# A change to a kernel

A Trainium2 kernel in raw Bass for eight cores. Each change is traced through the code before it is run; then its result is given, and at the end why.

## The inputs

From the reference program:

~~~python
D_MODEL = 1024
BATCH = 2
SEQ = 16384
DEPTH = 2
DEC_BATCH = 8
DEC_SEQ = 16
PAST_LEN = 1024
CHUNK = 64
WINDOW = 128
N_WIN_CHUNKS = WINDOW // CHUNK
HEAD_DIM = 64
N_Q_HEADS = 8
N_KV_HEADS = 2
GROUP = N_Q_HEADS // N_KV_HEADS
ATTN_WIDTH = N_Q_HEADS * HEAD_DIM
KV_WIDTH = N_KV_HEADS * HEAD_DIM
POOL_WINDOWS = (2, 4, 8, 16)
N_POOL_GROUPS = 4
POOL_WIDTH = 512
POOL_GROUP_DIM = POOL_WIDTH // N_POOL_GROUPS
POOL_MAXW = max(POOL_WINDOWS)
POOL_HIST = POOL_MAXW - 1
N_BRANCHES = 2
IN_WIDTH = ATTN_WIDTH + 2 * KV_WIDTH + POOL_WIDTH + N_BRANCHES * D_MODEL
D_FF = 2816
CONV_WIDTH = 3
CONV_HIST = CONV_WIDTH - 1
EPS = 1e-6
NEG_INF = -1e30
kernel_name = "hybrid_streaming_swa_pool_convffn_step"
def setup_inputs(seed: int = 0) -> dict:
    key = jax.random.key(seed)
    ks = jax.random.split(key, 24)
    def nrm(k, shape, scale):
        return jax.random.normal(k, shape, jnp.float32) * scale
    return {
        'x_prompt': nrm(ks[0], (BATCH, SEQ, D_MODEL), 1.0),
        'x_sample': nrm(ks[1], (DEC_BATCH, DEC_SEQ, D_MODEL), 1.0),
        'cache_k': nrm(ks[2], (DEPTH, DEC_BATCH, WINDOW, N_KV_HEADS, HEAD_DIM), 1.0),
        'cache_v': nrm(ks[3], (DEPTH, DEC_BATCH, WINDOW, N_KV_HEADS, HEAD_DIM), 1.0),
        'state_pool': nrm(ks[4], (DEPTH, DEC_BATCH, POOL_HIST, POOL_WIDTH), 1.0),
        'state_conv': nrm(ks[5], (DEPTH, DEC_BATCH, CONV_HIST, 2 * D_FF), 1.0),
        'norm_mix': 1.0 + nrm(ks[6], (DEPTH, D_MODEL), 0.05),
        'w_in': nrm(ks[7], (DEPTH, D_MODEL, IN_WIDTH), D_MODEL ** -0.5),
        'q_norm': 1.0 + nrm(ks[8], (DEPTH, HEAD_DIM), 0.05),
        'k_norm': 1.0 + nrm(ks[9], (DEPTH, HEAD_DIM), 0.05),
        'sinks': nrm(ks[10], (DEPTH, N_Q_HEADS), 1.0),
        'w_pool': nrm(ks[11], (DEPTH, N_POOL_GROUPS, POOL_GROUP_DIM, POOL_GROUP_DIM), POOL_GROUP_DIM ** -0.5),
        'pool_scale': 1.0 + nrm(ks[12], (DEPTH, POOL_WIDTH), 0.05),
        'w_br_attn': nrm(ks[13], (DEPTH, ATTN_WIDTH, D_MODEL), ATTN_WIDTH ** -0.5),
        'w_br_pool': nrm(ks[14], (DEPTH, POOL_WIDTH, D_MODEL), POOL_WIDTH ** -0.5),
        'gate_bias': nrm(ks[15], (DEPTH, N_BRANCHES, D_MODEL), 0.01),
        'w_out': nrm(ks[16], (DEPTH, D_MODEL, D_MODEL), D_MODEL ** -0.5),
        'norm_ffn': 1.0 + nrm(ks[17], (DEPTH, D_MODEL), 0.05),
        'w_up': nrm(ks[18], (DEPTH, D_MODEL, 2 * D_FF), D_MODEL ** -0.5),
        'conv_w': nrm(ks[19], (DEPTH, CONV_WIDTH, 2 * D_FF), CONV_WIDTH ** -0.5),
        'conv_b': nrm(ks[20], (DEPTH, 2 * D_FF), 0.01),
        'w_down': nrm(ks[21], (DEPTH, D_FF, D_MODEL), D_FF ** -0.5),
    }
~~~

## The kernel

This version passes the check below. Parts that the changes do not touch are left out, as marked.

~~~python
from contextlib import ExitStack
import numpy as np
import concourse.bass as bass
import concourse.mybir as mybir
from concourse.bass_utils import run_bass_kernel_spmd
F32 = mybir.dt.float32
BF16 = mybir.dt.bfloat16
ACTF = mybir.ActivationFunctionType
ALU = mybir.AluOpType
NCORES = 8
D = 1024
KT = 8
OWN = 4096
HALO = 384
TS = 16
TP = HALO + OWN
TT = TP + TS
EPS = 1e-6
DFF = 2816
NCH = 44
NJ = 22
PVL = 222
NXS = 4
NFG = 9
FW = 480
N0 = HALO + TS
NE = 194 + TS
MIX_UNITS = [("kv", 2048), ("q", 4096), ("pin", 4096), ("eg0", 4096), ("eg1", 4096), ("eg2", 4096), ("eg3", 4096),
             ("bra", 4096), ("brp", 4096), ("out0", 4096), ("out1", 4096)]
FFN_UNITS = [(f"up{f}", 4096) for f in range(11)] + [(f"dn{u}", 4096 if u < 5 else 2048) for u in range(6)]
UNITS = MIX_UNITS + FFN_UNITS
SIZE = dict(UNITS)
NU = len(UNITS)
UIDX = {n: i for i, (n, _) in enumerate(UNITS)}
OFF_G = [0, 8]
OFF_GB = 16
OFF_PS = 32
OFF_CW = [36, 80, 124]
OFF_CB = 168
OFF_GQ = 212
OFF_GK = 213
OFF_SK = 214
class Banks:
    def __init__(self, n=8):
        self.n = n
        self.clock = 0
        self.rel = {b: b - n for b in range(n)}
        self.busy = set()
        self.old = {}
    def get(self):
        b = min((b for b in range(self.n) if b not in self.busy), key=lambda x: self.rel[x])
        self.busy.add(b)
        return b
    def pair(self):
        c = [b for b in range(0, self.n, 2) if b not in self.busy and b + 1 not in self.busy]
        if not c:
            c = [b for b in range(self.n - 1) if b not in self.busy and b + 1 not in self.busy]
        b = min(c, key=lambda x: max(self.rel[x], self.rel[x + 1]))
        self.busy |= {b, b + 1}
        return b
    def put(self, *bs):
        for b in bs:
            self.clock += 1
            self.busy.discard(b)
            self.rel[b] = self.clock
# ... lines 66 to 75 left out
    g.l, g.i, g.k, g.own, g.last, g.par = l, 0, f"{l}m0", False, False, 0
    g.N, g.PE, g.samp = N0, HALO, HALO
    g.C0 = 190 if l == 0 else 254
# ... lines 79 to 87 left out
        g.l, g.i, g.k, g.own, g.last, g.par = l, i, f"{l}m{i}", True, i == 8, i % 2
        g.N = g.PE = 384 if l == 1 and i == 1 else 512
        g.C0, g.lead0, g.samp = 0, 0, None
# ... lines 91 to 98 left out
    first = 192 if l == 0 else HALO
# ... lines 100 to 123 left out
    def __init__(self):
        self.n = 0
        self.ends = {}
    def take(self, ended_by, slot=None):
        if slot is None:
            slot = self.n % NXS
            self.n += 1
        prev = self.ends.get(slot)
        self.ends[slot] = (f"xs{slot}", ended_by) if ended_by[0] == "st" else ("dve_xn", ended_by)
        return slot, prev
def order_of_work(mg, fg, nm):
    sl = Slots()
    out = []
    add = out.append
    ncast = [0]
    def cast():
        if ncast[0] < len(CASTS):
            add(("cast", ncast[0]))
            ncast[0] += 1
    def load(J, p, slot=None):
        J.slot[p], prev = sl.take((J.k, 2 * p + 1), slot)
        add(("load", J, p, prev))
    def rload(g, p, slot=None):
        g.slot[p], prev = sl.take(("st", g.k, p), slot)
        add(("rload", g, p, prev))
    def loads(J):
        for p in range(4):
            load(J, p)
    def scales(J):
        add(("root", J))
        for p in range(4):
            add(("scale", J, p))
    def projections(G, pooled=True):
        vs = [("v", G, t) for t in list(range(len(G.tiles))) + (["s"] if G.samp else [])]
        def p(j):
            return [("pin", G, j), ("win", G, j)] if pooled else []
        def d(j):
            return [("dT", G, j)] if pooled else []
        def q(c):
            return [("qk", G, c), ("sq", G, c)]
        return [q("k") + ([] if pooled else vs), p(3) + q(0) + [("rms", G, "k")], p(2) + q(1) + [("rms", G, 0)], p(1) + q(2) + [("rms", G, 1)] + d(3),
                q(3) + [("rms", G, 2)] + p(0), (vs[:2] if pooled else []) + [("rms", G, 3)] + (vs[2:] if pooled else []), d(2) + d(1) + d(0)
                + ([("pins", G)] if G.samp else []) + [("state", G)]]
    def att(G):
        n = len(G.att)
        steps = [[] for _ in range(2 * n + 1)]
        for a in range(n):
            steps[2 * a].append(("S", G, a))
            steps[2 * a + 1].append(("PV", G, a))
            steps[2 * a + 2].insert(0, ("T", G, a))
        return steps
    def att_close(*Gs):
        A = [(G, a) for G in Gs for a in range(len(G.att))]
        steps = []
        for i in range(len(A) + 2):
            steps.append(([("T",) + A[i - 2]] if 0 <= i - 2 < len(A) else []) + ([("PV",) + A[i - 1]] if 0 <= i - 1 < len(A) else [])
                         + ([("S",) + A[i]] if i < len(A) else []))
        return steps
    def mixer(l, i, steps):
        G, last = mg[l][i], i == 8
        job = nm[l, "f", 0] if last else nm[l, "m", i + 2] if 1 <= i <= 6 else None
        steps = list(steps)
# ... lines 186 to 222 left out
    def ffn_up(l, g, mid):
        for j in range(NJ):
            add(("up", g, j, 0))
            add(("up", g, j, 1))
            if j > 0:
                add(("gelu", g, j - 1))
            mid(j)
        add(("gelu", g, NJ - 1))
        if g.last or g.samp:
            add(("cstate", g))
# ... lines 233 to 248 left out
    def head():
        G0, G1, G2 = mg[0][0:3]
        n0, n1, n2 = (nm[0, "m", i] for i in range(3))
        for p in range(4):
            add(("x2k", n0, p))
        scales(n0)
        out.extend([("qk", G0, "k"), ("sq", G0, "k")])
        out.extend([("v", G0, t) for t in (0, 1, 2, "s")])
        add(("rms", G0, "k"))
        for p in range(4):
            add(("x2k", n1, p))
        scales(n1)
        add(("xe", G0))
        out.extend([("qk", G1, "k"), ("sq", G1, "k"), ("v", G1, 0), ("v", G1, 1), ("rms", G1, "k"), ("v", G1, 2), ("v", G1, 3)])
        for p in range(4):
            load(n2, p)
        for j in (3, 2, 1, 0):
            out.extend([("pin", G0, j), ("win", G0, j)])
        add(("dT", G0, 3))
        for j in (3, 2, 1, 0):
            if j:
                add(("dT", G0, j - 1))
                out.extend([("pin", G1, j), ("win", G1, j)])
            add(("stat", n2, 3 - j))
        out.extend([("pins", G0), ("state", G0), ("fold2", n2), ("wpt", 0)])
        Q = [(G, c) for c in range(4) for G in (G0, G1)]
        for n in range(10):
            if n < 8:
                out.extend([("qk",) + Q[n], ("sq",) + Q[n]])
            if n >= 2:
                add(("rms",) + Q[n - 2])
            if n == 0:
                add(("fold3", n2))
            if n == 2:
                scales(n2)
            if n % 2 and n < 8:
                add(("dT", G1, 3 - n // 2))
            if n == 1:
                out.extend([("pin", G1, 0), ("win", G1, 0)])
        steps = att_close(G0, G1)
        *parts, rest = projections(G2)
        for part in parts:
            out.extend(part)
            if steps:
                out.extend(steps.pop(0))
        for g in range(4):
            add(("fold", 0, g))
        out.extend(rest)
        return steps
    def change():
        g = fg[0][8]
        G0, G1, G2 = mg[1][0:3]
        n0, n1, n2 = (nm[1, "m", i] for i in range(3))
# ... lines 302 to 347 left out
        steps = att_close(G0, G1)
# ... lines 349 to 414 left out
CASTS = [(0, n) for n, _ in FFN_UNITS] + [(1, n) for n, _ in UNITS]
BASE = 16512
END = 229344
def build(marks, final):
    nc = bass.Bass("TRN2", target_bir_lowering=False)
    def din(name, shape, dt=F32):
        return nc.dram_tensor(name, list(shape), dt, kind="ExternalInput").ap()
    def dout(name, shape, dt=F32):
        return nc.dram_tensor(name, list(shape), dt, kind="ExternalOutput").ap()
    xT = din("xT", [KT, 128, TT])
    x0p = din("x0p", [4, 128, 2, N0])
    wun = din("wun", [2 * NU, 128, 4096])
    wpt_d = din("wpt", [2, 128, 512])
    pvec = din("pvec", [128, 2 * PVL])
    expA_d = din("expA", [128, 8, 128])
    expB_d = din("expB", [128, 8, 128])
# ... lines 431 to 448 left out
    xm = [nc.dram_tensor(f"xm{l}", [KT, 128, TT], F32, kind="Internal").ap() for l in range(2)]
    x1 = nc.dram_tensor("x1", [KT, 128, TT], F32, kind="Internal").ap()
    wb = nc.dram_tensor("wb", [2 * NU, 128, 4096], BF16, kind="Internal").ap()
    with ExitStack() as es:
        off = {}
        def tile(name, shape, dt, at_):
            n = (int(np.prod(shape[1:])) * (4 if dt == F32 else 2) + 31) // 32 * 32
            off[name] = (at_, at_ + n)
            assert at_ + n <= END, name
            return nc.alloc_sbuf_tensor_at(name, list(shape), dt, offset=at_)
        top = [BASE]
        def sb(name, shape, dt):
            t = tile(name, shape, dt, top[0])
            top[0] = off[name][1]
            return t
# ... lines 464 to 480 left out
        sqx = [sb(f"sqx{i}", [128, 512], F32) for i in range(3)]
        xn0 = sb("xn0", [128, KT, 512], BF16)
        U0 = top[0]
        wt = {}
        def mixw(n):
            wt[n] = sb("w_" + n, [128, SIZE[n]], BF16)
# ... lines 487 to 492 left out
        expAB = [sb(f"exp{i}", [128, 8, 128], F32) for i in range(2)]
        PT = [sb(f"PT{i}", [128, 2, 1024], BF16) for i in range(2)]
        pinb = [sb(f"pinb{i}", [128, 528], F32) for i in range(3)]
        win = [sb(f"win{i}", [128, 528], F32) for i in range(2)]
# ... lines 497 to 499 left out
        wpt = sb("wpt_s", [128, 512], BF16)
# ... lines 501 to 531 left out
        M = off["mixT"][0]
        onesf = tile("onesf", [128, 128], F32, off["aT0"][0])
        srt = [tile(f"srt{i}", [128, 512], F32, off[f"tg0{i}"][0]) for i in range(2)]
        sq = [tile(f"sq{i}", [128, 512], BF16, off[f"tg1{i}"][0]) for i in range(2)]
        wraw = tile("wraw", [128, 512], F32, off["atok0"][0])
        xst = [tile("xst0", [128, KT, N0], F32, M + 8192 - KT * N0 * 4), tile("xst1", [128, KT, 512], F32, off["w_out0"][0])]
        mixE = tile("mixE", [128, KT, NE], BF16, M)
        xE = tile("xE", [128, KT, NE], BF16, M + 8192 - 2 * KT * NE)
        q1 = [tile("q1a", [128, 4, 512], BF16, off["w_out1"][0]), tile("q1b", [128, 4, 384], BF16, off["xE"][0] - 3072)]
        xs += [tile(f"xsl{4 + i}", [128, 2, 512], F32, off["w_eg0"][0] + 4096 * i) for i in range(2)]
        top[0] = U0
        for n, sz in FFN_UNITS[:11]:
            wt[n] = sb("w_" + n, [128, sz], BF16)
# ... lines 545 to 551 left out
        psb = es.enter_context(nc.psum_tensor("psb", [128, 8, 512], F32))
        def pvc(l, o, n=1):
            return pv[:, l * PVL + o: l * PVL + o + n]
        def wv(n, k):
            return wt[n][:, 0:SIZE[n]].rearrange("p (k c) -> p k c", k=k)
        mg = [mixer_groups(l) for l in range(2)]
        fg = [ffn_groups(l) for l in range(2)]
        xn, aT, dT = [xn0, xn1], [aT0, aT1], [dT0, dT1]
# ... lines 560 to 591 left out
        for l in range(2):
            for g in mg[l]:
                J = nm[l, "m", g.i] = Norm()
# ... lines 595 to 597 left out
            for g in fg[l]:
                J = nm[l, "f", g.i] = Norm()
# ... lines 600 to 602 left out
        for (l, kind, i), J in nm.items():
            J.src = ("xT" if l == 0 else "x1") if kind == "m" else f"xm{l}"
            J.A, J.B = min(s[0] for s in J.segs), max(s[1] for s in J.segs)
            J.slot = {}
            J.adds = "dve" if J.k == "0m2" else "pool"
        AG = order_of_work(mg, fg, nm)
        dram = {"xT": xT, "x1": x1, "xm0": xm[0], "xm1": xm[1]}
        def stored_by(src, t, n):
            if src == "xT":
                return []
            gs, segs = (mg[int(src[2])], "rsegs") if src[1] == "m" else (fg[0], "osegs")
            return [g for g in gs for (a, b, u) in (g.rsegs if segs == "rsegs" else g.osegs) if u < t + n and t < u + b - a]
        def rows(x, p, t, n):
            return x[2 * p:2 * p + 2, :, t:t + n].rearrange("k p t -> p k t")
        sems, value, bank = {}, {}, {}
        def sem(name):
            if name not in sems:
                sems[name] = es.enter_context(nc.semaphore(name))
            return sems[name]
        def up(name, key, n=1):
            value[name] = value.get(name, 0) + n
            marks[name, key] = value[name]
            return sem(name), n
        def at(name, key):
            assert not final or (name, key) in marks, (name, key)
            return sem(name), marks.get((name, key), 0)
        sq_turn = {it[1:]: i for i, it in enumerate([it for it in AG if it[0] == "sq"])}
        sq_at = list(sq_turn)
        pin_turn = {it[1:]: i for i, it in enumerate([it for it in AG if it[0] == "pin"])}
        pin_at = list(pin_turn)
        att_turn = {it[1:]: i for i, it in enumerate([it for it in AG if it[0] == "S"])}
        mix_turn = {it[1:]: i for i, it in enumerate([it for it in AG if it[0] == "E"])}
        mix_at = list(mix_turn)
        G0_, GL = mg[0][0], mg[0][8]
        def span_of(G, c):
            return 0 if c == "k" else G.C0
        def flat(G):
            return G.i < 3
        PB = Banks()
        def pe(e):
            def take(key, *ended):
                b = PB.get()
                bank[key] = b
                old = PB.old.get(b)
                PB.old[b] = ended
                return b, old
            e.wait_ge(*at("dve_const", 0))
            for it in AG:
                k, G = it[0], it[1]
                if k == "x2k":
                    J, p = it[1:]
                    if p == 0:
                        b, old = take(("n", J.k), "dve_xn", (J.k, 7))
                        if old:
                            e.wait_ge(*at(*old))
                    b = bank["n", J.k]
                    for h in range(2):
                        kk = 2 * p + h
                        e.wait_ge(*at("dve_x2" if h else "act_x2", (J.k, kk)))
                        e.matmul(out=psb[:, b, J.A:J.B], lhsT=onesf[:, :], rhs=sqx[kk % 3][:, J.A:J.B],
                                 start=kk == 0, stop=kk == 7).then_inc(*up("pe_x2", (J.k, kk)))
                elif k == "root" and G.keep is None:
                    b, old = take(("n", G.k), "dve_xn", (G.k, 7))
                    if old:
# ... lines 667 to 672 left out
                elif k == "qk":
# ... lines 674 to 676 left out
                    b, old = take(("qk", G.k, c), "dve_qk", (G.k, c))
                    if old:
                        e.wait_ge(*at(*old))
                    if G.first and c in ("k", 0):
                        e.wait_ge(*at(f"w{G.l}_{n}", G.l))
                    if G.i == 0 and c == 0:
                        e.wait_ge(*at("dve_xe", G.k))
                    X, O = (G.X, 0) if c == "k" else (G.eX, G.off)
                    for kk in range(KT):
                        if c == "k":
                            e.wait_ge(*at("dve_xn", (G.k, kk)))
                        ins = e.matmul(out=psb[:, b, a:G.N], lhsT=w[:, kk, col:col + 128], rhs=X[:, kk, a - O:G.N - O],
                                       start=kk == 0, stop=kk == KT - 1)
                    ins.then_inc(*up("pe_qk", (G.k, c)))
                elif k == "rms":
                    c = it[2]
                    a, s = span_of(G, c), sq_turn[G, c] % 2
                    b, old = take(("rms", G.k, c), "act_ln", (G.k, c))
# ... lines 695 to 713 left out
                elif k == "pin":
# ... lines 715 to 718 left out
                    b, old = take(("pin", G.k, j), name, (G.k, j))
                    if old:
                        e.wait_ge(*at(*old))
                    if G.i == 0 and j == 3:
                        e.wait_ge(*at(f"w{G.l}_pin", G.l))
                    for kk in range(KT):
                        ins = e.matmul(out=psb[:, b, a:G.N], lhsT=w[:, kk, j * 128:(j + 1) * 128], rhs=G.X[:, kk, a:G.N],
                                       start=kk == 0, stop=kk == KT - 1)
# ... lines 727 to 902 left out
        def act(e):
            e.dma_start(out=xst[0][:, 2:4, :], in_=x0p[1]).then_inc(*up("xst0_1", 0, 16))
            e.dma_start(out=xst[0][:, 6:8, :], in_=x0p[3]).then_inc(*up("xst0_3", 0, 16))
            e.dma_start(out=xst[1][:, 2:4, :], in_=rows(xT, 1, HALO, 512)).then_inc(*up("xst1_1", 0, 16))
            e.dma_start(out=xst[1][:, 6:8, :], in_=rows(xT, 3, HALO, 512)).then_inc(*up("xst1_3", 0, 16))
            e.wait_ge(*at("dve_const", 0))
            e.activation(out=warm[:, :], in_=epst[:, :], func=ACTF.Ln)
            before = None
            for it in AG:
                k, G = it[0], it[1]
                if k == "x2k":
                    J, p = it[1:]
                    kk = 2 * p
                    if J.keep == 1 and kk == 0:
                        e.wait_ge(*at("pe_x2", (G0_.k, 7)))
                    if kk >= 3:
                        e.wait_ge(*at("pe_x2", (J.k, kk - 3)))
                    e.wait_ge(*at(f"xst{J.keep}_{p}", 0))
                    e.activation(out=sqx[kk % 3][:, J.A:J.B], in_=xst[J.keep][:, kk, J.A:J.B],
                                 func=ACTF.Square).then_inc(*up("act_x2", (J.k, kk)))
                    before = ("pe_x2", (J.k, 7))
                elif k == "stat":
                    J, p = it[1:]
# ... lines 926 to 928 left out
                    before = (f"{J.adds}_hl", (J.k, "sub"))
                    e.wait_ge(*at(f"xs{s}", ("ld", J.k, p)))
                    if J.zero is not None:
                        e.wait_ge(*at("pool_zero", (J.k, p)))
                    for h in range(2):
                        kk = 2 * p + h
                        if kk >= 3:
                            e.wait_ge(*at(f"{J.adds}_x2s", (J.k, kk - 2)))
                        b = 0 if kk == 0 else 1 + kk % 2
                        e.activation(out=sqx[b][:, J.A:J.B], in_=xs[s][:, h, J.A:J.B],
# ... lines 939 to 957 left out
                elif k == "sq":
# ... lines 959 to 968 left out
                    e.activation(out=sq[n % 2][:, a:G.N], in_=psb[:, bank["qk", G.k, c], a:G.N],
                                 func=ACTF.Square).then_inc(*up("act_sq", (G.k, c)))
                elif k == "rms":
                    c = it[2]
# ... lines 973 to 977 left out
                    e.activation(out=r, in_=psb[:, bank["rms", G.k, c], a:G.N], func=ACTF.Ln, bias=epst[:, 0:1],
                                 scale=1.0).then_inc(*up("act_ln", (G.k, c)))
                    e.wait_ge(*at("act_ln", (G.k, c)))
                    e.activation(out=r, in_=r, func=ACTF.Exp, scale=-0.5).then_inc(*up("act_rt", (G.k, c)))
                elif k == "pin":
                    j = it[2]
                    n = pin_turn[G, j]
                    pb, b = pinb[n % 3], bank["pin", G.k, j]
                    if n >= 3:
                        P, pj = pin_at[n - 3]
                        e.wait_ge(*at("dve_dT", (P.k, pj)))
                        e.wait_ge(*at("pool_ph", (P.k, pj)))
                    e.wait_ge(*at("pe_pin", (G.k, j)))
                    if G.own:
                        e.activation(out=pb[:, 16:16 + G.N], in_=psb[:, b, 0:G.N], func=ACTF.Copy).then_inc(*up("act_pin", (G.k, j)))
                    else:
                        e.activation(out=pb[:, 0:16 + G.PE - G.C0], in_=psb[:, b, G.C0 - 16:G.PE],
                                     func=ACTF.Copy).then_inc(*up("act_pin", (G.k, j)))
                        if G.l == 1 and j == 3:
                            e.wait_ge(*at("dve_pins", G0_.k))
                        e.activation(out=pS0[:, j, 16:32], in_=psb[:, b, G.samp:G.samp + TS],
                                     func=ACTF.Copy).then_inc(*up("act_pinS", (G.k, j)))
                elif k == "wpt" and G == 0:
                    for l in range(2):
# ... lines 1002 to 1085 left out
        def add_squares(e, J, p):
            for h in range(2):
                kk = 2 * p + h
                if kk == 0:
                    continue
                e.wait_ge(*at("act_x2", (J.k, kk)))
                if kk > 1:
                    e.wait_ge(*at(f"{J.adds}_x2s", (J.k, kk - 1)))
                e.tensor_tensor(out=sqx[0][:, J.A:J.B], in0=sqx[0][:, J.A:J.B], in1=sqx[1 + kk % 2][:, J.A:J.B],
                                op=ALU.add).then_inc(*up(f"{J.adds}_x2s", (J.k, kk)))
        def halves_of_sum(e, J):
            A, B = J.A, J.B
            e.wait_ge(*at("act_fold", (J.k, 1)))
            e.tensor_tensor(out=sqx[0][:, A:B], in0=sqx[0][:, A:B], in1=sqx[1][:, A:B],
                            op=ALU.add).then_inc(*up(f"{J.adds}_hl", (J.k, "sum")))
            if J in norm_before:
                e.wait_ge(*at("pe_norm", norm_before[J].k))
            e.wait_ge(*at(f"{J.adds}_hl", (J.k, "sum")))
            e.tensor_copy(out=nhl[:, 1, A:B], in_=sqx[0][:, A:B]).then_inc(*up(f"{J.adds}_hl", (J.k, "high")))
            e.wait_ge(*at(f"{J.adds}_hl", (J.k, "high")))
            e.tensor_tensor(out=nhl[:, 0, A:B], in0=sqx[0][:, A:B], in1=nhl[:, 1, A:B],
                            op=ALU.subtract).then_inc(*up(f"{J.adds}_hl", (J.k, "sub")))
        def dve(e):
            e.memset(onesf[:], 1.0 / D)
# ... lines 1110 to 1115 left out
            e.wait_ge(*at("c_pv", 0))
            for it in AG:
                k, G = it[0], it[1]
                if k == "x2k":
                    J, p = it[1:]
                    kk = 2 * p + 1
                    if J.keep == 1 and kk == 1:
                        e.wait_ge(*at("pe_x2", (G0_.k, 7)))
                    if kk >= 3:
                        e.wait_ge(*at("pe_x2", (J.k, kk - 3)))
                    e.wait_ge(*at(f"xst{J.keep}_{p}", 0))
                    x = xst[J.keep][:, kk, J.A:J.B]
                    e.tensor_tensor(out=sqx[kk % 3][:, J.A:J.B], in0=x, in1=x, op=ALU.mult).then_inc(*up("dve_x2", (J.k, kk)))
                elif k == "scale":
                    J, p = it[1:]
# ... lines 1131 to 1152 left out
                elif k == "rms":
                    c = it[2]
                    r, b = srt[sq_turn[G, c] % 2], bank["qk", G.k, c]
                    if c == "k" and G.i >= 3:
                        P = mg[G.l][G.i - 1]
# ... lines 1158 to 1171 left out
                elif k == "v":
# ... lines 1173 to 1175 left out
                    if t == 0 and G.i >= 3:
                        P = mg[G.l][G.i - 1]
                        e.wait_ge(*at("pe_pv", (P.k, len(P.att) - 1)))
                    if t == "s" or (G.last and t == 3):
                        if (G.l, t) != (0, "s"):
                            e.wait_ge(*at("st_o32", (G0_.k, "s") if G.l == 0 else (GL.k, 3) if t == "s" else (mg[1][0].k, "s")))
                        e.wait_ge(*at("pe_v", (G.k, t)))
                        e.tensor_copy(out=o32[0:n, :], in_=src)
# ... lines 1184 to 1186 left out
                elif k == "dT":
                    j = it[2]
                    n = G.N if G.own else G.PE - G.C0
                    pb, cur = pinb[pin_turn[G, j] % 3], win[win_last[G, j]]
                    src = pb[:, 16:16 + n] if flat(G) else psb[:, bank["pin", G.k, j], 0:n]
                    o = G.eD[:, j, G.C0 - G.off:G.PE - G.off]
                    e.wait_ge(*at("pool_win", (G.k, j, j)))
# ... lines 1194 to 1252 left out
                elif k == "PV":
                    a = it[2]
                    n, pi, b = G.att[a][1], att_turn[G, a] % 2, bank["pv", G.k, a]
                    O = psb[0:n, b:b + 2, 0:260].rearrange("p g (h e) -> p g h e", h=4)
# ... lines 1257 to 1341 left out
        win_first, win_last = {}, {}
        z = 0
        for (G, j) in pin_at:
            win_first[G, j] = 1 - z
            z = win_last[G, j] = (1 - z + j) % 2
        def first_load(e, n, parts=1):
            h = SIZE[n] // parts
            for i in range(parts):
                e.dma_start(out=wt[n][:, i * h:(i + 1) * h], in_=wun[UIDX[n], :, i * h:(i + 1) * h]).then_inc(*up("w0_" + n, 0, 16))
        def pool(e):
            first_load(e, "kv")
            for b in range(2):
# ... lines 1354 to 1356 left out
            e.wait_ge(*at("c_hv", 0))
            e.tensor_copy(out=Vg0[:, :, :, 64:66].rearrange("p t g e -> p (t g) e"),
                          in_=hvt[:, 0:1].unsqueeze(1).to_broadcast([128, 6, 2])).then_inc(*up("pool_ones", 0))
            e.wait_ge(*at("xst1_1", 0))
            first_load(e, "pin", 2)
            e.wait_ge(*at("xs1", ("ld", mg[0][2].k, 1)))
            first_load(e, "q", 2)
            e.dma_start(out=ident[:], in_=ident_d).then_inc(*up("c_ident", 0, 16))
            e.dma_start(out=kcache[:], in_=ckT_d[0]).then_inc(*up("kcache", 0, 16))
            e.dma_start(out=Vcache[:, :, 0:64], in_=cv_d[0]).then_inc(*up("Vcache", 0, 16))
            for n in ("brp", "eg0", "bra", "eg1", "eg2", "eg3"):
                first_load(e, n)
            e.wait_ge(*at("dve_xn", (mg[0][1].k, 7)))
            first_load(e, "out0")
            for it in AG:
# ... lines 1372 to 1381 left out
                elif k == "win":
                    j = it[2]
                    i = pin_turn[G, j]
                    pb, n = pinb[i % 3], G.N if G.own else G.PE - G.C0
                    if G.own:
                        P = mg[G.l][G.i - 1]
                        if i >= 3:
                            Q, qj = pin_at[i - 3]
                            e.wait_ge(*at("dve_dT", (Q.k, qj)))
                        e.wait_ge(*at("pool_ph", (P.k, j)))
                        e.tensor_copy(out=pb[:, 0:16], in_=phist[:, j, :]).then_inc(*up("pool_h0", (G.k, j)))
                        e.wait_ge(*at("pool_h0", (G.k, j)))
                    e.wait_ge(*at("act_pin", (G.k, j)))
                    cur, z = pb, win_first[G, j]
                    for s in range(j + 1):
                        d, lo = 1 << s, 16 - sum(1 << u for u in range(s + 1, j + 1))
                        if s == 1 and i > 0:
                            Q, qj = pin_at[i - 1]
                            e.wait_ge(*at("dve_dT", (Q.k, qj)))
                        if s == 0 and i > 1:
                            Q, qj = pin_at[i - 2]
                            e.wait_ge(*at("dve_dT", (Q.k, qj)))
                        if s == 0 and i > 0:
                            Q, qj = pin_at[i - 1]
                            e.wait_ge(*at("pool_win", (Q.k, qj, qj)))
                        if s > 0:
                            e.wait_ge(*at("pool_win", (G.k, j, s - 1)))
# ... lines 1409 to 1411 left out
                    if G.l == 1 and G.i == 0 and j == 3:
                        e.wait_ge(*at("st_ph", 0))
                    e.tensor_copy(out=phist[:, j, :], in_=pb[:, n:n + 16]).then_inc(*up("pool_ph", (G.k, j)))
                elif k == "E" and G.l == 0 and G.i == 0 and it[2] == 0:
                    e.wait_ge(*at("pe_s", (mg[0][1].k, len(mg[0][1].att) - 1, 1)))
                    first_load(e, "out1")
                elif k == "cast":
                    n = it[1]
                    l, u = CASTS[n]
                    i = l * NU + UIDX[u]
                    if n >= 4:
                        e.wait_ge(*at(f"cast{n % 4}", CASTS[n - 4]))
                    e.dma_start(out=wb[i, :, 0:SIZE[u]], in_=wun[i, :, 0:SIZE[u]]).then_inc(*up(f"cast{n % 4}", (l, u), 16))
                elif k == "corr":
                    l = it[1]
# ... lines 1427 to 1461 left out
        def sp(e):
# ... lines 1463 to 1466 left out
            e.dma_start(out=xst[1][:, 0:2, :], in_=rows(xT, 0, HALO, 512)).then_inc(*up("xst1_0", 0, 16))
            e.dma_start(out=xst[1][:, 4:6, :], in_=rows(xT, 2, HALO, 512)).then_inc(*up("xst1_2", 0, 16))
            e.wait_ge(*at("c_pv", 0))
            e.dma_start(out=pv[:, PVL:], in_=pvec[:, PVL:]).then_inc(*up("c_pv", 1, 16))
# ... lines 1471 to 1475 left out
            for it in AG:
                k, G = it[0], it[1]
                if k == "load":
                    J, p, prev = it[1:]
                    s = J.slot[p]
                    if J.k == "0m2" and p == 0:
                        e.wait_ge(*at("xst1_0", 0))
                        e.wait_ge(*at("xst1_2", 0))
                    if prev:
                        e.wait_ge(*at(*prev))
                    if s >= NXS and p == 0:
# ... lines 1487 to 1489 left out
                    for (a, b, t) in J.segs:
                        for g in stored_by(J.src, t, b - a):
                            e.wait_ge(*at(f"xs{g.slot[p]}", ("st", g.k, p)))
                        e.dma_start(out=xs[s][:, :, a:b], in_=rows(dram[J.src], p, t, b - a)).then_inc(*up(f"xs{s}", ("ld", J.k, p), 16))
                    if J.k == "0m2" and p == 3:
                        for i, d in enumerate((expA_d, expB_d)):
                            e.dma_start(out=expAB[i][:], in_=d).then_inc(*up(f"exp{i}", 0, 16))
                elif k == "rload":
                    g, p, prev = it[1:]
                    s = g.slot[p]
# ... lines 1500 to 1572 left out
def build_nc():
    marks = {}
    build(marks, False)
    return build(marks, True)
def _fm(a, k):
    C = a.shape[1]
    return np.ascontiguousarray(a.reshape(k, 128, C).transpose(1, 0, 2)).reshape(128, k * C)
def _pack_units(w_in, w_br_attn, w_br_pool, w_out, w_up, w_down):
    out = np.zeros((2 * NU, 128, 4096), np.float32)
    def put(l, n, a):
        out[l * NU + UIDX[n], :, 0:a.shape[1]] = a
# ... lines 1584 to 1638 left out
_NC_CACHE = {}
def kernel(x_prompt, x_sample, cache_k, cache_v, state_pool, state_conv,
# ... lines 1641 to 1644 left out
    wun = _pack_units(f(w_in), f(w_br_attn), f(w_br_pool), f(w_out), f(w_up), f(w_down))
    wpt = np.ascontiguousarray(f(w_pool).transpose(0, 3, 1, 2)).reshape(2, 128, 512)
    pvt = _pack_vec(f(norm_mix), f(norm_ffn), f(gate_bias), f(pool_scale), f(conv_w), f(conv_b), f(q_norm), f(k_norm), f(sinks))
    expA, expB, ident, inv_any, inv_first = _const_tables()
    B = x_prompt.shape[0]
# ... lines 1650 to 1674 left out
    R = res.results
# ... lines 1676 to 1683 left out
    def kfix(a):
        return np.ascontiguousarray(a.transpose(0, 2, 1)).reshape(2, a.shape[2], 2, 64)
    def pfix(a):
        return np.ascontiguousarray(a[:, :, :, 1:16].transpose(0, 3, 2, 1)).reshape(2, 15, 512)
    def cfix(a):
        return np.ascontiguousarray(a.transpose(0, 3, 2, 1)).reshape(2, 2, NCH * 128)
# ... lines 1690 to 1702 left out
~~~

## The check

Each version is built for the chip and then run in the instruction-level simulator with its race detector on. The run must end, and the outputs must be finite and agree with the reference within bounds. A version can fail by a data race, a semaphore race, a deadlock, NaN or inf, wrong values, a read of memory that it has not written, or a refusal by the build. The simulator fills memory that was never written with NaN and refuses most reads of bytes that still belong to an earlier tile.

## Change 1, to the kernel above

~~~diff
--- before.py
+++ after.py
@@ -252,48 +252,56 @@
         for p in range(4):
             add(("x2k", n0, p))
         scales(n0)
-        out.extend([("qk", G0, "k"), ("sq", G0, "k")])
-        out.extend([("v", G0, t) for t in (0, 1, 2, "s")])
-        add(("rms", G0, "k"))
+        add(("xe", G0))
         for p in range(4):
             add(("x2k", n1, p))
-        scales(n1)
-        add(("xe", G0))
-        out.extend([("qk", G1, "k"), ("sq", G1, "k"), ("v", G1, 0), ("v", G1, 1), ("rms", G1, "k"), ("v", G1, 2), ("v", G1, 3)])
+        out.extend([("qk", G0, "k"), ("root", n1), ("sq", G0, "k"), ("scale", n1, 0)])
+        out.extend([("v", G0, t) for t in (0, 1, 2, "s")])
+        out.extend([("scale", n1, 1), ("scale", n1, 2), ("scale", n1, 3), ("rms", G0, "k")])
         for p in range(4):
             load(n2, p)
+        for c in range(4):
+            out.extend([("qk", G0, c), ("sq", G0, c)] + ([("rms", G0, c - 1)] if c else []))
+        out.extend([("qk", G1, "k"), ("sq", G1, "k"), ("rms", G0, 3), ("v", G1, 0), ("v", G1, 1), ("rms", G1, "k"), ("v", G1, 2), ("v", G1, 3)])
+        steps = att_close(G0)
+        add(("wpt", 0))
+        for c in range(4):
+            out.extend([("qk", G1, c), ("sq", G1, c)] + ([("rms", G1, c - 1)] if c else []))
+            out.extend(steps.pop(0))
+            add(("stat", n2, c))
         for j in (3, 2, 1, 0):
             out.extend([("pin", G0, j), ("win", G0, j)])
-        add(("dT", G0, 3))
-        for j in (3, 2, 1, 0):
-            if j:
-                add(("dT", G0, j - 1))
-                out.extend([("pin", G1, j), ("win", G1, j)])
-            add(("stat", n2, 3 - j))
-        out.extend([("pins", G0), ("state", G0), ("fold2", n2), ("wpt", 0)])
-        Q = [(G, c) for c in range(4) for G in (G0, G1)]
-        for n in range(10):
-            if n < 8:
-                out.extend([("qk",) + Q[n], ("sq",) + Q[n]])
-            if n >= 2:
-                add(("rms",) + Q[n - 2])
-            if n == 0:
-                add(("fold3", n2))
-            if n == 2:
-                scales(n2)
-            if n % 2 and n < 8:
-                add(("dT", G1, 3 - n // 2))
-            if n == 1:
-                out.extend([("pin", G1, 0), ("win", G1, 0)])
-        steps = att_close(G0, G1)
-        *parts, rest = projections(G2)
-        for part in parts:
-            out.extend(part)
+            if j == 3:
+                add(("rms", G1, 3))
+        out.extend(steps.pop(0))
+        add(("fold2", n2))
+        steps = att_close(G1)
+        for j in (3, 2, 1):
+            out.extend([("pin", G1, j), ("win", G1, j)])
+            out.extend(steps.pop(0))
+            add(("dT", G0, j))
+        add(("fold3", n2))
+        scales(n2)
+        add(("dT", G0, 0))
+        out.extend([("qk", G2, "k"), ("sq", G2, "k"), ("dT", G1, 3)])
+        out.extend([("v", G2, 0), ("v", G2, 1), ("rms", G2, "k"), ("v", G2, 2), ("v", G2, 3)])
+        for c in range(4):
+            out.extend([("qk", G2, c), ("sq", G2, c)] + ([("rms", G2, c - 1)] if c else []))
             if steps:
                 out.extend(steps.pop(0))
-        for g in range(4):
-            add(("fold", 0, g))
-        out.extend(rest)
+            if c == 0:
+                out.extend([("pin", G1, 0), ("win", G1, 0)])
+            if c:
+                add(("dT", G1, 3 - c))
+        out.extend([("pins", G0), ("state", G0)])
+        for j in (3, 2, 1, 0):
+            out.extend([("pin", G2, j), ("win", G2, j)])
+            if j == 3:
+                add(("rms", G2, 3))
+        add(("dT", G1, 0))
+        for f in range(4):
+            add(("fold", 0, f))
+        out.extend([("dT", G2, j) for j in (3, 2, 1, 0)])
         return steps
     def change():
         g = fg[0][8]
@@ -538,6 +546,7 @@
         mixE = tile("mixE", [128, KT, NE], BF16, M)
         xE = tile("xE", [128, KT, NE], BF16, M + 8192 - 2 * KT * NE)
         q1 = [tile("q1a", [128, 4, 512], BF16, off["w_out1"][0]), tile("q1b", [128, 4, 384], BF16, off["xE"][0] - 3072)]
+        pq0 = tile("pq0", [128, 4, 16 + HALO - 190], F32, M - 4096)
         xs += [tile(f"xsl{4 + i}", [128, 2, 512], F32, off["w_eg0"][0] + 4096 * i) for i in range(2)]
         top[0] = U0
         for n, sz in FFN_UNITS[:11]:
@@ -604,7 +613,7 @@
             J.src = ("xT" if l == 0 else "x1") if kind == "m" else f"xm{l}"
             J.A, J.B = min(s[0] for s in J.segs), max(s[1] for s in J.segs)
             J.slot = {}
-            J.adds = "dve" if J.k == "0m2" else "pool"
+            J.adds = "pool"
         AG = order_of_work(mg, fg, nm)
         dram = {"xT": xT, "x1": x1, "xm0": xm[0], "xm1": xm[1]}
         def stored_by(src, t, n):
@@ -630,6 +639,10 @@
         sq_at = list(sq_turn)
         pin_turn = {it[1:]: i for i, it in enumerate([it for it in AG if it[0] == "pin"])}
         pin_at = list(pin_turn)
+        pb_at = [x for x in pin_at if x[0] is not mg[0][0]]
+        pb_turn = {x: i for i, x in enumerate(pb_at)}
+        def pin_tile(G, j):
+            return pq0[:, j, :] if G is mg[0][0] else pinb[pb_turn[G, j] % 3]
         att_turn = {it[1:]: i for i, it in enumerate([it for it in AG if it[0] == "S"])}
         mix_turn = {it[1:]: i for i, it in enumerate([it for it in AG if it[0] == "E"])}
         mix_at = list(mix_turn)
@@ -646,6 +659,10 @@
                 old = PB.old.get(b)
                 PB.old[b] = ended
                 return b, old
+            def sum_squares(J, kk):
+                e.wait_ge(*at("dve_x2" if J.keep == 0 and kk % 2 else "act_x2", (J.k, kk)))
+                e.matmul(out=psb[:, bank["n", J.k], J.A:J.B], lhsT=onesf[:, :], rhs=sqx[kk % 3][:, J.A:J.B],
+                         start=kk == 0, stop=kk == 7).then_inc(*up("pe_x2", (J.k, kk)))
             e.wait_ge(*at("dve_const", 0))
             for it in AG:
                 k, G = it[0], it[1]
@@ -655,12 +672,9 @@
                         b, old = take(("n", J.k), "dve_xn", (J.k, 7))
                         if old:
                             e.wait_ge(*at(*old))
-                    b = bank["n", J.k]
-                    for h in range(2):
-                        kk = 2 * p + h
-                        e.wait_ge(*at("dve_x2" if h else "act_x2", (J.k, kk)))
-                        e.matmul(out=psb[:, b, J.A:J.B], lhsT=onesf[:, :], rhs=sqx[kk % 3][:, J.A:J.B],
-                                 start=kk == 0, stop=kk == 7).then_inc(*up("pe_x2", (J.k, kk)))
+                    if J.keep == 0:
+                        sum_squares(J, 2 * p)
+                        sum_squares(J, 2 * p + 1)
                 elif k == "root" and G.keep is None:
                     b, old = take(("n", G.k), "dve_xn", (G.k, 7))
                     if old:
@@ -687,7 +701,11 @@
                             e.wait_ge(*at("dve_xn", (G.k, kk)))
                         ins = e.matmul(out=psb[:, b, a:G.N], lhsT=w[:, kk, col:col + 128], rhs=X[:, kk, a - O:G.N - O],
                                        start=kk == 0, stop=kk == KT - 1)
+                        if c == "k" and G is G0_ and kk < KT - 1:
+                            sum_squares(mg[0][1].J, kk)
                     ins.then_inc(*up("pe_qk", (G.k, c)))
+                    if c == "k" and G is G0_:
+                        sum_squares(mg[0][1].J, KT - 1)
                 elif k == "rms":
                     c = it[2]
                     a, s = span_of(G, c), sq_turn[G, c] % 2
@@ -912,14 +930,14 @@
                 k, G = it[0], it[1]
                 if k == "x2k":
                     J, p = it[1:]
-                    kk = 2 * p
-                    if J.keep == 1 and kk == 0:
+                    if J.keep == 1 and p == 0:
                         e.wait_ge(*at("pe_x2", (G0_.k, 7)))
-                    if kk >= 3:
-                        e.wait_ge(*at("pe_x2", (J.k, kk - 3)))
                     e.wait_ge(*at(f"xst{J.keep}_{p}", 0))
-                    e.activation(out=sqx[kk % 3][:, J.A:J.B], in_=xst[J.keep][:, kk, J.A:J.B],
-                                 func=ACTF.Square).then_inc(*up("act_x2", (J.k, kk)))
+                    for kk in range(2 * p, 2 * p + 1 + J.keep):
+                        if kk >= 3:
+                            e.wait_ge(*at("pe_x2", (J.k, kk - 3)))
+                        e.activation(out=sqx[kk % 3][:, J.A:J.B], in_=xst[J.keep][:, kk, J.A:J.B],
+                                     func=ACTF.Square).then_inc(*up("act_x2", (J.k, kk)))
                     before = ("pe_x2", (J.k, 7))
                 elif k == "stat":
                     J, p = it[1:]
@@ -981,10 +999,9 @@
                     e.activation(out=r, in_=r, func=ACTF.Exp, scale=-0.5).then_inc(*up("act_rt", (G.k, c)))
                 elif k == "pin":
                     j = it[2]
-                    n = pin_turn[G, j]
-                    pb, b = pinb[n % 3], bank["pin", G.k, j]
-                    if n >= 3:
-                        P, pj = pin_at[n - 3]
+                    pb, b = pin_tile(G, j), bank["pin", G.k, j]
+                    if pb_turn.get((G, j), 0) >= 3:
+                        P, pj = pb_at[pb_turn[G, j] - 3]
                         e.wait_ge(*at("dve_dT", (P.k, pj)))
                         e.wait_ge(*at("pool_ph", (P.k, pj)))
                     e.wait_ge(*at("pe_pin", (G.k, j)))
@@ -1116,11 +1133,9 @@
             e.wait_ge(*at("c_pv", 0))
             for it in AG:
                 k, G = it[0], it[1]
-                if k == "x2k":
+                if k == "x2k" and G.keep == 0:
                     J, p = it[1:]
                     kk = 2 * p + 1
-                    if J.keep == 1 and kk == 1:
-                        e.wait_ge(*at("pe_x2", (G0_.k, 7)))
                     if kk >= 3:
                         e.wait_ge(*at("pe_x2", (J.k, kk - 3)))
                     e.wait_ge(*at(f"xst{J.keep}_{p}", 0))
@@ -1187,7 +1202,7 @@
                 elif k == "dT":
                     j = it[2]
                     n = G.N if G.own else G.PE - G.C0
-                    pb, cur = pinb[pin_turn[G, j] % 3], win[win_last[G, j]]
+                    pb, cur = pin_tile(G, j), win[win_last[G, j]]
                     src = pb[:, 16:16 + n] if flat(G) else psb[:, bank["pin", G.k, j], 0:n]
                     o = G.eD[:, j, G.C0 - G.off:G.PE - G.off]
                     e.wait_ge(*at("pool_win", (G.k, j, j)))
@@ -1357,13 +1372,13 @@
             e.wait_ge(*at("c_hv", 0))
             e.tensor_copy(out=Vg0[:, :, :, 64:66].rearrange("p t g e -> p (t g) e"),
                           in_=hvt[:, 0:1].unsqueeze(1).to_broadcast([128, 6, 2])).then_inc(*up("pool_ones", 0))
-            e.wait_ge(*at("xst1_1", 0))
-            first_load(e, "pin", 2)
-            e.wait_ge(*at("xs1", ("ld", mg[0][2].k, 1)))
+            e.wait_ge(*at("xst1_0", 0))
             first_load(e, "q", 2)
             e.dma_start(out=ident[:], in_=ident_d).then_inc(*up("c_ident", 0, 16))
             e.dma_start(out=kcache[:], in_=ckT_d[0]).then_inc(*up("kcache", 0, 16))
             e.dma_start(out=Vcache[:, :, 0:64], in_=cv_d[0]).then_inc(*up("Vcache", 0, 16))
+            e.wait_ge(*at("xs0", ("ld", mg[0][2].k, 0)))
+            first_load(e, "pin", 2)
             for n in ("brp", "eg0", "bra", "eg1", "eg2", "eg3"):
                 first_load(e, n)
             e.wait_ge(*at("dve_xn", (mg[0][1].k, 7)))
@@ -1382,11 +1397,11 @@
                 elif k == "win":
                     j = it[2]
                     i = pin_turn[G, j]
-                    pb, n = pinb[i % 3], G.N if G.own else G.PE - G.C0
+                    pb, n = pin_tile(G, j), G.N if G.own else G.PE - G.C0
                     if G.own:
                         P = mg[G.l][G.i - 1]
-                        if i >= 3:
-                            Q, qj = pin_at[i - 3]
+                        if pb_turn[G, j] >= 3:
+                            Q, qj = pb_at[pb_turn[G, j] - 3]
                             e.wait_ge(*at("dve_dT", (Q.k, qj)))
                         e.wait_ge(*at("pool_ph", (P.k, j)))
                         e.tensor_copy(out=pb[:, 0:16], in_=phist[:, j, :]).then_inc(*up("pool_h0", (G.k, j)))
@@ -1414,6 +1429,7 @@
                     e.tensor_copy(out=phist[:, j, :], in_=pb[:, n:n + 16]).then_inc(*up("pool_ph", (G.k, j)))
                 elif k == "E" and G.l == 0 and G.i == 0 and it[2] == 0:
                     e.wait_ge(*at("pe_s", (mg[0][1].k, len(mg[0][1].att) - 1, 1)))
+                    e.wait_ge(*at("dve_dT", (G.k, 0)))
                     first_load(e, "out1")
                 elif k == "cast":
                     n = it[1]
@@ -1479,8 +1495,9 @@
                     J, p, prev = it[1:]
                     s = J.slot[p]
                     if J.k == "0m2" and p == 0:
-                        e.wait_ge(*at("xst1_0", 0))
-                        e.wait_ge(*at("xst1_2", 0))
+                        e.wait_ge(sem("w0_q"), 16)
+                        for i, d in enumerate((expA_d, expB_d)):
+                            e.dma_start(out=expAB[i][:], in_=d).then_inc(*up(f"exp{i}", 0, 16))
                     if prev:
                         e.wait_ge(*at(*prev))
                     if s >= NXS and p == 0:
@@ -1491,9 +1508,6 @@
                         for g in stored_by(J.src, t, b - a):
                             e.wait_ge(*at(f"xs{g.slot[p]}", ("st", g.k, p)))
                         e.dma_start(out=xs[s][:, :, a:b], in_=rows(dram[J.src], p, t, b - a)).then_inc(*up(f"xs{s}", ("ld", J.k, p), 16))
-                    if J.k == "0m2" and p == 3:
-                        for i, d in enumerate((expA_d, expB_d)):
-                            e.dma_start(out=expAB[i][:], in_=d).then_inc(*up(f"exp{i}", 0, 16))
                 elif k == "rload":
                     g, p, prev = it[1:]
                     s = g.slot[p]
~~~

### Trace

1. Inventory, in diff order.
- `head()`: new order. `xe` comes early, `x2k` for n1 goes before G0's k projection, and G0/G1 queries, attention, pins and `dT` are reshuffled.
- `pq0`: new F32 tile [128,4,210] at `M - 4096`.
- `J.adds`: "pool" for every norm, 0m2 included.
- `pb_at`, `pb_turn`, `pin_tile`: G0 of layer 0 uses `pq0`; the rest rotate over `pinb`.
- PE: `sum_squares`; n1's sums interleave with G0's k matmuls.
- ACT `x2k`: all eight squares when `keep == 1`. DVE `x2k` runs only for `keep == 0`.
- ACT `pin`, DVE `dT`, Pool `win`: new tile and turn lookups.
- Pool: "q" is loaded after `xst1_0`, "pin" after the xs0 load; the `out1` load also waits `dve_dT (G.k, 0)`.
- SP: the 0m2 load waits `sem("w0_q"), 16`; the exp tables are issued there instead of after p == 3.

2. `x2k` for n1. ACT writes `sqx[kk % 3]`, waiting `pe_x2 (0m0,7)` at first and then `pe_x2 (J.k, kk-3)`. For kk=3, slot 0 was last read by PE's kk=0, which is covered. PE waits `act_x2` for each kk, because `J.keep == 0` is false. The last one, kk=7, follows the k matmul's increment. No removed DVE increment is awaited: `"dve_x2" if J.keep == 0 and kk % 2` selects it only for n0.

3. Can PE and ACT lock here? PE alternates `dve_xn (0m0,kk)` with `act_x2 (0m1,kk)`. DVE's scales for n0 depend on n0's sums, finished earlier. ACT's kk=3 needs only PE's kk=0. PE's sums sit in bank `("n", 0m1)` and the projection in its own bank, so the two open accumulation groups never share a zero region. No cycle is present.

4. `pq0` size: 4 * 210 * 4 = 3360 bytes, M-4096 to M-736. ACT writes `pb[:, 0:16 + G.PE - G.C0]` = 0:210, an exact fit; `phist` reads 194:210. It overlaps `xst0` (M-4608 to M+8192). `xst0`'s readers end before n0's `dve_xn`, which PE awaited before any pin, and ACT waits `pe_pin`. If it lies in `w_out1`, as the added wait suggests (the layout lines are left out), the out1 load is held by `dve_dT (G.k, 0)`. Pool's own phist copy was awaited by G1's `pool_ph (P.k, j)`.

5. `q1a` takes 4096 bytes from the start of `w_out1`. Its end meets M-4096 if `w_out1` ends at M, so no overlap with `pq0` shows. Those allocation lines are left out.

6. Attention steps. `att_close` yields len(att)+2 lists. The G0 part pops four and then one; three blocks (two prompt, one sample) would match five. G1 with four gives six: three pops, then the guarded ones. `G.att` is left out.

7. Window chain on Pool. `pin_at` is G0 3,2,1,0, G1 3,2,1,0, G2 3,2,1,0. `win (G0,2)` waits at s=1 for `dve_dT (G0,3)`, which DVE reaches after attention work. `win (G1,3)`, i=4, waits at s=1 for `dve_dT (G0,0)`, which stands after `scales(n2)` on DVE. Those scales need the sum that Pool now adds. Is there a cycle? `fold2` stands before `win (G1,3)` in the list; if `halves_of_sum` runs there, its predecessor `win (G0,0)` needs only `dT (G0,2)`, earlier on DVE. The Pool lines for the folds are left out, so this stays open but looks intended.

8. Duplicate. `if c: add(("dT", G1, 3 - c))` gives 2, 1, 0 for c=1,2,3, and then `add(("dT", G1, 0))` comes again. The mark keeps the later value. `win (G2,3)`, i=8, waits for it at s=1, where it overwrites `win_last[G1,0]`; its s=0 goes to the other buffer. ACT's G2 pin 1 (turn 6, tile 0) waits the same mark. Nothing before the second `dT` on DVE needs either, so these waits close no cycle; both wait for the later mark, so neither overwrites the repeat's sources before it; the lines that write the output are only partly printed.

9. ACT's pin (G2,0), turn 7, waits `dve_dT (G2,3)`, which DVE issues after the four `("fold", 0, f)`. If ACT had part of those folds this would lock. Those lines are left out, so nothing is concluded.

10. Loads. Pool's "q" waits `xst1_0`, issued by SP before its loop. SP's 0m2 load waits `w0_q`; Pool's "pin" waits xs0's load. The chain is one-way, so it does not hang. The exp tables move earlier and go to their own tiles under the same semaphores.

11. How is `w0_q` counted? `first_load(e, "q", 2)` runs `for i in range(parts)` and each half ends in `.then_inc(*up("w0_" + n, 0, 16))`. Two DMAs are issued back to back with no wait between them, and the total is 32. Every use through `at` sees the mark 32. The new line is `e.wait_ge(sem("w0_q"), 16)`, half of the total.

12. Can other increments than the first half's meet that 16? The Trainium skill's DMA page states that a DMA's 16 comes as separate +1 writes from engines that finish independently, and that two DMAs in flight on one semaphore can fill each other's count. It also says DMAs through one queue do not complete in order. So 8 from the first half and 8 from the second can pass the wait. No line orders the second half after SP's wait, nor the first half before the second.

13. Does the data suffer? The wait is only pacing: the loads behind it do not read `wt["q"]`, and PE still waits for 32. Values would therefore stay right. But a wait that different increments can meet is present on every run, and the check names semaphore races. The printed uses of `at` for loads that share one key take the final mark; this wait bypasses it.

14. Weighing. The fault met first is the SP wait at 16 on a semaphore with two unordered +16 DMAs, early in the run. Behind it, and unsettled, are the possible stalls around the folds (steps 7 and 9). The forecast is a semaphore race on `w0_q`; a pass would need the detector to treat the two Pool-queue DMAs as ordered.

Verdict before the run: it fails with a semaphore race (chance of passing: 23 in 100).

### Result

The version failed with a semaphore race.

~~~text
SemaphoreRace: SP (I-38259) waits for semaphore $110 w0_q >= 16, which can be met by Pool (I-34989) (incremented it to 16) and also by Pool (I-34990) (incremented it to 32): on hardware the wait may pass after either.
~~~

## Trying a fix

Steps 11 and 12 found this fault: SP's `wait_ge(sem("w0_q"), 16)` is the message's wait on $110, and Pool I-34989 and I-34990 are the two halves that bring 16 and 32. SP must wait for the recorded total, 32, which only both together reach.

~~~diff
--- before.py
+++ after.py
@@ -1496,5 +1496,5 @@
                     s = J.slot[p]
                     if J.k == "0m2" and p == 0:
-                        e.wait_ge(sem("w0_q"), 16)
+                        e.wait_ge(*at("w0_q", 0))
                         for i, d in enumerate((expA_d, expB_d)):
                             e.dma_start(out=expAB[i][:], in_=d).then_inc(*up(f"exp{i}", 0, 16))
~~~

The mark for `("w0_q", 0)` is 32, which neither half reaches alone, so no other increment can meet the wait. Pool issues both halves after `xst1_0`, before it waits for the xs0 load, so the longer wait closes no cycle. Every other printed wait on a split load uses its mark. The risk left is a fault hidden behind the first, a stall around the folds of steps 7 and 9; the reordering otherwise looks guarded, so a pass is likelier. Chance of passing: 77 in 100.

The patched version deadlocked.

~~~text
DeadlockException: Deadlock detected!
simulate(): machine quiescent with 5 timeline(s) still parked — deadlock:
  Core 0: DVE waits for PE, PE waits for ACT, ACT waits for DVE.
  Core 0: DVE is stuck at I-28409 (EventSemaphore, just before kernel.py:1293): pe_fold (Sem133) is 7 and must be >= 8. PE I-878 (Matmult, kernel.py:820) would add 1, but comes 1 instruction after I-877, where PE is stuck; 8 more instructions would add to it.
  Core 0: PE is stuck at I-877 (EventSemaphore, just before kernel.py:820): act_pin (Sem128) is 11 and must be >= 12. ACT I-21883 (Activation, kernel.py:1009) would add 1, but comes 3 instructions after I-21880, where ACT is stuck; 60 more instructions would add to it.
[cut]
~~~

### A second try, on top of the first

The first fault is gone, and a deadlock that it hid now shows. DVE needs `pe_fold` 8 and finds 7. PE, stuck at I-877 before the matmul that would add it, needs `act_pin` 12, the twelfth pin, (G2,0); likely its bank is reused by the last fold. ACT is stuck three instructions before that pin. The cut text hides its wait, but (G2,0) has `pb_turn` 7, so ACT waits for `dve_dT` of turn 4, (G2,3). `head()` puts that `dT` after the four folds, where DVE cannot reach it; the old `projections(G2)` put it before them. The last added line of `head()` set this off. `dT` (G2,3) has to stand before the folds and after `dT` (G1,0), which Pool's `win` (G2,3) awaits. Moving that one item keeps the new order of the pins.

~~~diff
--- before.py
+++ after.py
@@ -300,7 +300,8 @@
                 add(("rms", G2, 3))
         add(("dT", G1, 0))
+        add(("dT", G2, 3))
         for f in range(4):
             add(("fold", 0, f))
-        out.extend([("dT", G2, j) for j in (3, 2, 1, 0)])
+        out.extend([("dT", G2, j) for j in (2, 1, 0)])
         return steps
     def change():
~~~

DVE now reaches `dT` (G2,3) without a fold. Pool's `win` (G2,3) needs only `dT` (G1,0), which comes first, and ACT's pin (G2,3), which uses a free tile. ACT can then issue pin (G2,0), and PE can finish the folds. The other G2 `dT` items stay behind the folds, as `dT` 2, 1 and 0 did in the passing version. New risks are a wait in the left-out `dT` lines, and a race or space fault later in the run. Chance of passing: 80 in 100.

The patched version passed the check.

The run confirms that moving one item, `dT` (G2,3), ends the stall; it was not run on a chip. The patch cures both faults. SP gives up its release after half of q. The bank reuse was a guess at left-out lines. One reading in the last forecast is false: "needs only `dT` (G1,0)" leaves out `dT` (G1,2) and `dT` (G1,1), for which `win` (G2,3) also waits. Both stand earlier on DVE, so the conclusion holds. The forecast also says that `dT` (G2,3) has to stand before the folds; the message shows only that, with pin (G2,0) ahead of the folds, it has to stand before the wait at which DVE stopped, and which fold holds that wait is not printed.

## Why change 1 failed

A semaphore that two DMAs in flight both increment says which of them has landed only at the full total. The message names the two increments, and the Trainium skill's DMA page supports the rule for hardware. An increment that a wait does not count is safe when it is ordered after the wait, or after the increments that the wait counted. The second half of q is ordered after neither. Before the change every printed wait on a split load took its final mark through `at`.

The second fault has its own rule: an engine's order is the list's order, so an item that releases a tile has to stand before any item of the same engine that needs, through another engine, the next use of that tile. Here the tile is `pinb[1]`, shared by (G2,3) and (G2,0). Before the change `projections(G2)` put `d(3)` ahead of `p(0)` and of the folds, which kept DVE free to release the tile of (G2,3), at that time `pinb[2]`.

On a chip the wait may pass before the first half has landed. SP's next DMAs fill `expAB` and `xs` and do not read the q weights, and PE in the failing version still waited for 32. The early pass costs pacing, not values.

The trace in hindsight. The forecast of a semaphore race was right. Steps 11 and 12 decided it, and step 13 correctly found that the wait only paces. Step 14 left the stalls around the folds unsettled, and the first try's run showed that one was real. Step 9 had found ACT's wait for `dve_dT (G2,3)` behind the folds, but made the lock depend on ACT taking part in them; the run closed the cycle through PE instead, and step 9 drew no conclusion. The duplicate `("dT", G1, 0)` of step 8 stays in the patched version, so it does not fail the check. Step 7's order also stays, and the run ends. Steps 4 to 9 rested partly on left-out lines.

To carry over. When a change adds a wait for part of a semaphore's total, check whether several DMAs in flight increment that semaphore; a partial count does not tell which of them landed, so wait for the full total, give each its own semaphore, or order the later DMA after the wait or after the earlier one has landed. When a change reorders a shared work list, follow each tile's and bank's release through every engine, and do not leave a possible cycle open.
